# A change to a kernel

A Trainium2 kernel in Tile for eight cores. Each change is traced through the code before it is run; then its result is given, and at the end why.

## The inputs

From the reference program:

~~~python
D_MODEL = 1024
BATCH = 1
SEQ = 512
DEPTH = 1
ATTN_HEADS = 8
ATTN_HEAD_DIM = 64
ATTN_WIDTH = ATTN_HEADS * ATTN_HEAD_DIM
KV_LATENT = 128
IDX_HEADS = 8
IDX_HEAD_DIM = 64
TOPK_MAX = 256
Q_BLOCK = 128
POOL_WINDOWS = (2, 4, 8, 16)
POOL_GROUP = 128
POOL_WIDTH = len(POOL_WINDOWS) * POOL_GROUP
N_EXPERTS = 32
TOP_K_EXPERTS = 4
D_FF = 1024
SWIGLU_LIMIT = 7.0
SWIGLU_ALPHA = 1.702
MOE_BLOCK = 128
DEEPNORM_ALPHA = (2.0 * DEPTH) ** 0.25
DEEPNORM_BETA = (8.0 * DEPTH) ** -0.25
LN_EPS = 1e-5
N_MOD = 6
IN_SIZES = (ATTN_WIDTH, KV_LATENT, IDX_HEADS * IDX_HEAD_DIM, IDX_HEAD_DIM, IDX_HEADS, POOL_WIDTH, 2 * D_MODEL)
IN_COLS = sum(IN_SIZES)
kernel_name = 'hybrid_dsa_pool_moe_deepnorm_block'
_drawn_inputs = setup_float32
def setup_float32(seed: int = 0) -> dict:
    key = jax.random.key(0)
    ks = jax.random.split(key, 24)
    f32 = jnp.float32
    L, D, E, F, R = DEPTH, D_MODEL, N_EXPERTS, D_FF, KV_LATENT
    nrm = lambda k, shape, s: jax.random.normal(k, shape, f32) * s
    return {
        'x': nrm(ks[0], (BATCH, SEQ, D), 1.0),
        'c': nrm(ks[1], (BATCH, D), 1.0),
        'w_ada': nrm(ks[2], (L, D, N_MOD * D), 0.5 * D ** -0.5),
        'b_ada': nrm(ks[3], (L, N_MOD * D), 0.01),
        'w_in': nrm(ks[4], (L, D, IN_COLS), D ** -0.5),
        'kv_norm_g': 1.0 + nrm(ks[5], (L, R), 0.02),
        'w_uk': nrm(ks[6], (L, R, ATTN_HEADS, ATTN_HEAD_DIM), R ** -0.5),
        'w_uv': nrm(ks[7], (L, R, ATTN_HEADS, ATTN_HEAD_DIM), R ** -0.5),
        'w_pool_group': nrm(ks[8], (L, len(POOL_WINDOWS), POOL_GROUP, POOL_GROUP), POOL_GROUP ** -0.5),
        'pool_scale': 1.0 + nrm(ks[9], (L, POOL_WIDTH), 0.02),
        'w_branch_attn': nrm(ks[10], (L, ATTN_WIDTH, D), ATTN_WIDTH ** -0.5),
        'w_branch_pool': nrm(ks[11], (L, POOL_WIDTH, D), POOL_WIDTH ** -0.5),
        'w_out': nrm(ks[12], (L, D, D), D ** -0.5 * DEEPNORM_BETA),
        'ln1_g': 1.0 + nrm(ks[13], (L, D), 0.02),
        'ln1_b': nrm(ks[14], (L, D), 0.02),
        'w_router': nrm(ks[15], (L, D, E), D ** -0.5),
        'b_router': nrm(ks[16], (L, E), 0.01),
        'w_gate_up': nrm(ks[17], (L, E, D, 2 * F), D ** -0.5),
        'b_gate_up': nrm(ks[18], (L, E, 2 * F), 0.01),
        'w_down': nrm(ks[19], (L, E, F, D), F ** -0.5 * DEEPNORM_BETA),
        'b_down': nrm(ks[20], (L, E, D), 0.01),
        'ln2_g': 1.0 + nrm(ks[21], (L, D), 0.02),
        'ln2_b': nrm(ks[22], (L, D), 0.02),
    }
def setup_float32(seed=0):
    import zlib
    import numpy as np
    out = dict(_drawn_inputs(seed))
    spreads = {}
    factors = {'b_ada': 5.966,
     'kv_norm_g': 34.57,
     'pool_scale': 119.619,
     'b_router': 22.889,
     'b_gate_up': 55.741,
     'b_down': 39.512,
     'ln2_g': 21.023,
     'ln2_b': 21.408}
    for name, (base, spread) in spreads.items():
        noise = np.random.default_rng([zlib.crc32(name.encode()), seed]).standard_normal(out[name].shape)
        drawn = base * np.exp(spread * noise) if base else spread * noise
        out[name] = __import__('jax').numpy.asarray(drawn.astype(out[name].dtype))
    for name, factor in factors.items():
        out[name] = (out[name] * factor).astype(out[name].dtype)
    return out
def setup_inputs():
    return {k: jnp.asarray(v).astype(jnp.bfloat16) for k, v in setup_float32(0).items()}
~~~

## The kernel

This version passes the check below. Parts that the changes do not touch are left out, as marked.

~~~python
from concourse import mybir
import concourse.bass as bass
from concourse.dve_ops import TENSOR_ADD_SAT, TENSOR_MUL_SAT
BF = mybir.dt.bfloat16
F32 = mybir.dt.float32
I32 = mybir.dt.int32
ALU = mybir.AluOpType
ACTF = mybir.ActivationFunctionType
GROUPS = [list(range(8))]
ALPHA = 2.0 ** 0.25
EPS = 1e-5
NEG = -1.0e30
# ... lines 13 to 15 left out
def input_shard_spec():
    A = ("core_a", "core_b", "hbm")
    return {
        "w_ada": (None, None, A),
        "w_gate_up": (None, A, None, None),
        "b_gate_up": (None, A, None),
        "w_down": (None, A, None, None),
    }
def kernel(tc, ins, outs):
# ... lines 25 to 30 stand in the diff
        P0 = es.enter_context(tc.sbuf_pool(name="p0", bufs=1))
        PS = es.enter_context(tc.psum_pool(name="ps", bufs=8))
        SA = es.enter_context(tc.sbuf_pool(name="sa", bufs=1))
        WT = es.enter_context(tc.sbuf_pool(name="wt", bufs=1))
        def wt(shape, dt, name, off, bufs=1, tag=None):
            return WT.tile(shape, dt, name=name, tag=tag or name, bufs=bufs, offset=int(off * 1024))
        def ps(shape, dt=F32):
            return PS.tile(shape, dt, name="ps", tag="ps")
        def bc(ap, n):
            return ap.unsqueeze(2).broadcast_to([ap.shape[0], ap.shape[1], n])
        wgu = [None] * 4
        wdn = [None] * 4
        es1 = ExitStack()
        ST = es1.enter_context(tc.sbuf_pool(name="st", bufs=1))
        ET = mybir.EngineType
        wqi = wt([128, 8, 584], BF, "wqi", 0)
# ... lines 47 to 53 stand in the diff
        wada = wt([128, 8, 768], BF, "wada", 19.125)
        wuk = wt([128, 512], BF, "wuk", 79.125)
        wuv = wt([128, 512], BF, "wuv", 80.125)
        wpg = wt([128, 4, 128], BF, "wpg", 81.125)
        cv = P0.tile([8, 128], BF, name="cv")
        vpa = P0.tile([48, 128], BF, name="vpa")
        vp = P0.tile([40, 128], BF, name="vp")
# ... lines 61 to 67 stand in the diff
            d = SP.dma_start(out=out, in_=in_)
            if len(chain) >= depth:
                tc.add_manual_dep(d.ins, chain[-depth].ins.name, sync_dep, reason="bounds the DMA queue ahead of exchanges")
            if after is not None:
                tc.add_manual_dep(d.ins, after.ins.name, sync_dep, reason="keeps the queue free for an exchange")
            chain.append(d)
            return d
        win = ins["w_in"][0].rearrange("(k p) f -> p k f", p=128)
        wad = ins["w_ada"][0].rearrange("(k p) f -> p k f", p=128)
        xv = ins["x"][0].rearrange("(c p) f -> p c f", p=128)
        with tc.manual_schedule(engines={ET.PE, ET.DVE, ET.Activation, ET.Pool, ET.SP}):
            SP.dma_start(out=cv[:], in_=ins["c"][0].rearrange("(k p) -> k p", p=128))
            for h in range(4):
                load(wada[:, 2 * h:2 * h + 2, :], wad[:, 2 * h:2 * h + 2, :])
# ... lines 82 to 116 stand in the diff
            ident = P0.tile([128, 128], BF, name="ident")
            G.memset(ident[:], 0.0)
            G.affine_select(ident[:], ident[:], [[-1, 128]], ALU.not_equal, 1.0, base=0, channel_multiplier=1)
            mall = P0.tile([128, 8, 6], F32, name="mall")
            x1cm = tc.collective(replica_groups=GROUPS, shared_outs=[mall[:]], sems=1)
            x1c = x1cm.__enter__()
            psc = ps([128, 8], BF)
            T.transpose(psc[:], cv[:], ident[0:8, 0:8])
# ... lines 125 to 127 left out
            S.activation(ct[:], c32[:], ACTF.Tanh, scale=0.5)
            V.tensor_scalar(ct[:], ct[:], 1.0, 0.5, op0=ALU.add, op1=ALU.mult)
# ... lines 130 to 144 left out
            qib = ST.tile([128, 4, 2, 128], BF, name="qib")
            V.memset(qib[:], 0.0)
            qb = ST.tile([128, 4, 128], BF, name="qb", tag="qb")
            V.memset(qb[:], 0.0)
            cst = ST.tile([128, 960], BF, name="cst", tag="cst")
            V.memset(cst[:], 0.0)
            xT = ST.tile([128, 8, 528], BF, name="xT", tag="xT")
# ... lines 152 to 157 stand in the diff
                    T.matmul(pmod[:, m, :], wada[:, k, 128 * m:128 * m + 128], chl[:, k, :], start=k == 0, stop=k == 7)
# ... lines 159 to 165 stand in the diff
                G.affine_select(cst[64 * hf:64 * hf + 64, :], cst[64 * hf:64 * hf + 64, :], [[-1, 960]], ALU.is_ge, NEG, base=448, channel_multiplier=1)
            iot_i = ST.tile([128, CAP], I32, name="iot_i", tag="iot_i")
            G.iota(iot_i[:], [[1, CAP]], base=1, channel_multiplier=0)
            iot = P0.tile([128, CAP], F32, name="iot")
            G.tensor_copy(iot[:], iot_i[:])
            G.affine_select(tri[:], tri[:], [[1, 128]], ALU.is_gt, 0.0, base=0, channel_multiplier=-1)
            rci = ST.tile([128, 16], I32, name="rci")
            G.iota(rci[:], [[1, 16]], base=1, channel_multiplier=0)
            x1c.remote_dma_broadcast_einops(mall[:], mown[:], remote_sem=x1c.sems[0], repeat="R p f -> S p R f")
            kpi = ST.tile([33, 512], I32, name="kpi", tag="t3")
            kp = ST.tile([33, 512], BF, name="kp")
# ... lines 177 to 179 left out
            x1c.wait_inc(x1c.sems[0], 16, acquire=[mall[:]])
# ... lines 181 to 183 left out
            V.tensor_copy(hm[:], hms[:, bass.ds(pid, 1)])
            nhm = P0.tile([128, 1], F32, name="nhm")
            V.tensor_scalar(nhm[:], hm[:], -1.0, 1.0, op0=ALU.mult, op1=ALU.add)
            rcf = ST.tile([128, 16], F32, name="rcf")
            V.tensor_copy(rcf[:], rci[:])
            rc = ST.tile([128, 4, 64], F32, name="rc")
            rcd = ST.tile([128, 4, 16], F32, name="rcd")
# ... lines 191 to 193 left out
            for g, w in enumerate((2, 4, 8, 16)):
                V.tensor_scalar(rcd[:, g, :], rcd[:, g, :], nhm[:], float(w), op0=ALU.mult, op1=ALU.add)
            V.reciprocal(rc[:, :, 0:16], rcd[:])
            al = ST.tile([33, 4, 128], BF, name="al")
            for h in range(8):
                V.memset(al[:, h // 2, (h % 2) * 64:(h % 2) * 64 + 64], 2.0 ** -(h + 1))
            for k in range(8):
                pt = ps([128, 512], BF)
                for c in range(4):
                    T.transpose(pt[:, 128 * c:128 * c + 128], xr[:, c, 128 * k:128 * k + 128], ident[:])
                if k % 2:
                    V.tensor_copy(xT[:, k, 16:528], pt[:])
                else:
                    S.copy(xT[:, k, 16:528], pt[:])
            pva = ps([128, 48], BF)
# ... lines 209 to 216 stand in the diff
            V.tensor_scalar(sc1[:], mod[:, 8:16], 1.0, None, op0=ALU.add)
            sh1 = mod[:, 0:8]
            kw32 = SA.tile([128, 8, 64], F32, name="kw32", tag="kw32", offset=38912)
# ... lines 220 to 232 stand in the diff
            hh = ST.tile([128, 8, 80], BF, name="hh")
            S.copy(hh[:], h32[:])
            hl = ST.tile([128, 8, 64], BF, name="hl")
            V.tensor_tensor(hl[:], h32[:, :, 16:80], hh[:, :, 16:80], op=ALU.subtract)
            cw32 = SA.tile([128, 8, 128], F32, name="cw32", tag="cw32", offset=40960)
            G.tensor_tensor(cw32[:], wck[:], bc(sc1[:], 128), op=ALU.mult)
            cwh = SA.tile([128, 8, 128], BF, name="cwh", tag="cwh", offset=28672)
# ... lines 240 to 245 stand in the diff
            kb2 = P0.tile([64, 2], F32, name="kb2")
            V.tensor_copy(kb2[:], pkb[:])
            kb1 = P0.tile([64, 1], F32, name="kb1")
            V.tensor_tensor(kb1[:], kb2[:, 0:1], kb2[:, 1:2], op=ALU.add)
            pk = ps([128, 512])
            for i, w in enumerate((kwh, kwl)):
                for k in range(8):
                    T.matmul(pk[:], w[:, k].rearrange("p a b -> p (a b)"), xT[:, k, 16:528], start=(i == 0 and k == 0), stop=(i == 1 and k == 7))
            pkd = ps([128, 1])
# ... lines 255 to 262 stand in the diff
                    T.matmul(pq[:, g, :], wqi[:, k, 128 * g:128 + 128 * g], hh[:, k, 16:80], start=k == 0, stop=False)
                    T.matmul(pq[:, g, :], wqi[:, k, 128 * g:128 + 128 * g], hl[:, k, :], start=False, stop=k == 7)
            pw = ps([64, 8])
            for k in range(8):
                T.matmul(pw[:], hh[:, k, 16:80], wqi[:, k, 576:584], start=k == 0, stop=False)
                T.matmul(pw[:], hl[:, k, :], wqi[:, k, 576:584], start=False, stop=k == 7)
            kih = ST.tile([128, 512], BF, name="kih", tag="kih")
            V.tensor_scalar(kih[:], pk[:], kb[:], None, op0=ALU.add)
            kil = ST.tile([128, 512], BF, name="kil", tag="kil")
# ... lines 272 to 278 stand in the diff
            pw2 = ps([128, 8])
            T.matmul(pw2[:], ddt[0:64, :], wi64[:], start=True, stop=True)
            wi = P0.tile([128, 4], F32, name="wi")
            for hf in range(2):
                r = slice(64 * hf, 64 * hf + 64)
                S.copy(wi[r, :], pw2[r, :].rearrange("p (g t) -> p g t", t=2)[:, :, hf])
            acc = ST.tile([128, 512], F32, name="acc", tag="t4")
            for g in range(4):
                pd = ps([128, 512])
                T.matmul(pd[:], qib[:, g, 0, :], kih[:], start=True, stop=False)
                T.matmul(pd[:], qib[:, g, 1, :], kih[:], start=False, stop=False)
                T.matmul(pd[:], qib[:, g, 0, :], kil[:], start=False, stop=True)
                if g == 0:
                    V.tensor_scalar(acc[:], pd[:], 0.0, wi[:, 0:1], op0=ALU.max, op1=ALU.mult)
                else:
# ... lines 294 to 299 stand in the diff
            V.tensor_tensor(scr[:], psc2[:], cau[:], op=ALU.add)
# ... lines 301 to 307 stand in the diff
        mx = P0.tile([128, 8], F32, name="mx")
        selb = ST.tile([128, 512], BF, name="selb", tag="t1")
        for r in range(16):
            V.max(mx[:], scr[:])
            V.match_replace(scr[:], mx[:], scr[:], REPL)
        V.tensor_scalar(selb[:], scr[:], -2.0e38, NEG, op0=ALU.is_gt, op1=ALU.mult)
        pv = ps([128, 40], BF)
        T.transpose(pv[:, 0:NV], vp[0:NV, :], ident[0:NV, 0:NV])
        vT = P0.tile([128, 40], F32, name="vT")
        S.copy(vT[:, 0:NV], pv[:, 0:NV])
        def vcol(nm, n):
            return vT[:, vec[nm]:vec[nm] + n]
        shb = SA.tile([128, 8, 2, 128], BF, name="shb", tag="shb", offset=22016)
        G.tensor_copy(shb[:], shl[:].unsqueeze(3).broadcast_to([128, 8, 2, 128]))
        pc = ps([128, 4, 128])
        for c in range(4):
            for k in range(8):
                xc = xT[:, k, 16 + 128 * c:144 + 128 * c]
                T.matmul(pc[:, c, :], xc, cwh[:, k, :], start=k == 0, stop=False)
                T.matmul(pc[:, c, :], xc, cwl[:, k, :], start=False, stop=False)
# ... lines 328 to 333 stand in the diff
                T.matmul(pu[:, g, :], wu[:, k, 128 * g:128 * g + 128], hh[:, k, :], start=k == 0, stop=k == 7)
        csq = ST.tile([128, 4, 128], BF, name="csq", tag="t10")
        ssq = P0.tile([128, 4], F32, name="ssq")
        for c in range(4):
            S.activation(csq[:, c, :], pc[:, c, :], ACTF.Square, accum_out=ssq[:, c:c + 1])
        mhalf = P0.tile([128, 4], F32, name="mhalf")
        G.memset(mhalf[:], -0.5)
        G.tensor_scalar(ssq[:], ssq[:], 1.0 / 128.0, EPS, op0=ALU.mult, op1=ALU.add)
        G.tensor_tensor(ssq[:], ssq[:], mhalf[:], op=ALU.pow)
        u32 = ST.tile([128, 4, 80], F32, name="u32")
        S.copy(u32[:], pu[:])
        puk = ps([128, 512], BF)
        for g in range(4):
            T.transpose(puk[:, 128 * g:128 * g + 128], wuk[:, 128 * g:128 * g + 128], ident[:])
        pqq = ps([128, 4, 64])
        for g in range(4):
            for k in range(8):
                T.matmul(pqq[:, g, :], wq[:, k, 128 * g:128 * g + 128], hh[:, k, 16:80], start=k == 0, stop=k == 7)
        ck = ST.tile([128, 4, 128], BF, name="ck")
        for c in range(4):
            S.activation(ck[:, c, :], pc[:, c, :], ACTF.Copy, scale=ssq[:, c:c + 1])
        ukT = ST.tile([128, 512], BF, name="ukT", tag="kil")
        S.copy(ukT[:], puk[:])
        for hf in range(2):
            r = slice(64 * hf, 64 * hf + 64)
            S.copy(qb[r, :, r], pqq[r, :, :])
        pck = ps([128, 512], BF)
        for c in range(4):
            T.transpose(pck[:, 128 * c:128 * c + 128], ck[:, c, :], ident[:])
        pql = ps([128, 512])
        for g in range(4):
            T.matmul(pql[:, 128 * g:128 * g + 128], ukT[:, 128 * g:128 * g + 128], qb[:, g, :], start=True, stop=True)
        ckT = ST.tile([128, 512], BF, name="ckT")
# ... lines 367 to 372 stand in the diff
            cur = u32[:, g, :]
            n = 80
            st = 1
            while st < w:
                nx = ST.tile([128, 80], F32, name=f"pw{g}_{st}", tag=f"pw{st}")
                G.tensor_tensor(nx[:, 0:n - st], cur[:, st:n], cur[:, 0:n - st], op=ALU.add)
# ... lines 379 to 381 left out
            pm = ST.tile([128, 64], F32, name=f"pm{g}", tag="pm")
            G.tensor_tensor(pm[:], cur[:, n - 64:n], rc[:, g, :], op=ALU.mult)
            G.tensor_tensor(poo[:, g, :], pm[:], u32[:, g, 16:80], op=ALU.subtract)
        pls = []
        for g in range(4):
            pl = ps([128, 512])
            T.matmul(pl[:], ql[:, 128 * g:128 * g + 128], ckT[:], start=True, stop=False)
# ... lines 389 to 401 stand in the diff
        yp = ST.tile([128, 4, 64], BF, name="yp")
        for g in range(4):
            S.activation(yp[:, g, :], pyp[:, g, :], ACTF.Copy, scale=vcol("pool_scale", 4)[:, g:g + 1])
        sc2 = P0.tile([128, 8], F32, name="sc2")
        G.tensor_scalar(sc2[:], mod[:, 32:40], 1.0, None, op0=ALU.add)
# ... lines 407 to 409 left out
        G.tensor_tensor(hA[:], vcol("ln1_g", 8), sc2[:], op=ALU.mult)
        hB = P0.tile([128, 8], F32, name="hB")
        G.tensor_tensor(hB[:], vcol("ln1_b", 8), sc2[:], op=ALU.mult)
        G.tensor_tensor(hB[:], hB[:], mod[:, 24:32], op=ALU.add)
        axo = wt([128, 8, 64], F32, "axo", 31.125)
        G.tensor_scalar(axo[:], xo[:, :, 16:80], ALPHA, None, op0=ALU.mult)
        sm = P0.tile([128, 4], F32, name="sm")
        rs = P0.tile([128, 4], F32, name="rs")
        pp2 = ST.tile([128, 2, 4, 512], BF, name="pp2", tag="xT")
# ... lines 419 to 421 left out
        S.activation(dum[:], epst[:], ACTF.Exp)
        for g in range(4):
            T.matmul(pls[g][:], ident[:], selb[:], start=False, stop=True)
        for g in range(4):
            V.tensor_reduce(mxg[:, g:g + 1], pls[g][:], axis=mybir.AxisListType.X, op=ALU.max, negate=True)
            S.activation(pr[:, g, :], pls[g][:], ACTF.Exp, bias=mxg[:, g:g + 1], accum_out=sm[:, g:g + 1])
        pbp = ps([128, 8, 64])
        for j in range(8):
            for k in range(4):
                T.matmul(pbp[:, j, :], wbp[:, k, 128 * j:128 * j + 128], yp[:, k, :], start=k == 0, stop=k == 3)
# ... lines 432 to 437 stand in the diff
        T.transpose(pbt[:], bgu[:], ident[0:64, 0:64])
        bT = P0.tile([128, 4, 16], F32, name="bT")
        S.copy(bT[:].rearrange("p a b -> p (a b)"), pbt[:])
        G.tensor_scalar(bT[:, :, 8:16], bT[:, :, 8:16], 1.0, None, op0=ALU.add)
# ... lines 442 to 445 left out
        for g in range(4):
            for c in range(4):
                T.transpose(pps[c][:, 128 * g:128 * g + 128], pr[:, g, 128 * c:128 * c + 128], ident[:])
        for c in range(4):
            (V.tensor_copy if c % 2 else S.copy)(prT[:, c, :], pps[c][:])
        ol = ST.tile([128, 512], BF, name="ol", tag="t10")
        ya = ST.tile([128, 4, 64], BF, name="ya")
        for hf in range(2):
# ... lines 454 to 457 left out
            if hf:
                S.activation(ol[:, cs], pol[:], ACTF.Copy, scale=vcol("kv_norm_g", 1))
            else:
                V.tensor_scalar(ol[:, cs], pol[:], vcol("kv_norm_g", 1), None, op0=ALU.mult)
        for hf in range(2):
            pya = ps([128, 2, 128])
            for gg in range(2):
                g = 2 * hf + gg
                T.matmul(pya[:, gg, :], wuv[:, 128 * g:128 * g + 128], ol[:, 128 * g:128 * g + 128], start=True, stop=True)
            cp = S.copy if hf else V.tensor_copy
            cp(ya[0:64, 2 * hf:2 * hf + 2, :], pya[0:64, :, 0:64])
            cp(ya[64:128, 2 * hf:2 * hf + 2, :], pya[64:128, :, 64:128])
        S.activation(dum[:], epst[:], ACTF.Sqrt)
        ma = ST.tile([128, 8, 64], F32, name="ma", tag="t8")
        mix = wt([128, 8, 64], BF, "mix", 17.125)
        for hf in range(2):
            js = slice(4 * hf, 4 * hf + 4)
            pba = ps([128, 4, 64])
            for j in range(4 * hf, 4 * hf + 4):
                for k in range(4):
                    T.matmul(pba[:, j % 4, :], wba[:, k, 128 * j:128 * j + 128], ya[:, k, :], start=k == 0, stop=k == 3)
            V.scalar_tensor_tensor(ma[:, js, :], gt[:, js, :], 1.0, pba[:], op0=ALU.add, op1=ALU.mult)
            V.tensor_tensor(mix[:, js, :], ma[:, js, :], mp[:, js, :], op=ALU.add)
        es1.close()
        wo = wt([128, 8, 1024], BF, "wo", 0)
# ... lines 483 to 488 stand in the diff
            gv = ins["w_gate_up"][0, e].rearrange("(k p) f -> p k f", p=128)
            dv = ins["w_down"][0, e].rearrange("(k p) f -> p k f", p=128)
            for c in (0, 2, 1, 3):
                for h in range(2):
# ... lines 493 to 496 left out
            for o, i_ in todo[part]:
                load(o, i_, after=after)
                after = None
        load_expert(0, SA.tile([128, 8, 2048], BF, name="wguA", tag="wguA", offset=0), SA.tile([128, 8, 1024], BF, name="wdnA", tag="wdnA", offset=32768))
        load_expert(1, wt([128, 8, 2048], BF, "wguC", 35.125), wt([128, 8, 1024], BF, "wdnC", 67.125), part=slice(0, 6))
        SB = es.enter_context(tc.sbuf_pool(name="sb", bufs=1, reuse_waits="tile"))
        def warm(n):
            pdm = ps([128, 512])
            for i in range(n):
                T.matmul(pdm[:], ident[:], hot, start=True, stop=True)
        def layernorm_T(psum_half, gain, base, zz, zs, out, then=None):
            pst = ps([128, 128])
            halves = [psum_half(0), psum_half(1)]
            for hf in range(2):
                js = slice(4 * hf, 4 * hf + 4)
                if gain is None:
                    V.tensor_tensor(zz[:, js, :], halves[hf], base[:, js, :], op=ALU.add)
                else:
                    V.tensor_tensor(zz[:, js, :], halves[hf], bc(gain[:, js], 64), op=ALU.mult)
                    V.tensor_tensor(zz[:, js, :], zz[:, js, :], base[:, js, :], op=ALU.add)
                S.copy(zs[:, js, 0, :], zz[:, js, :])
# ... lines 518 to 525 left out
            V.tensor_scalar(vr[:], vr[:], 0.0, EPS, op0=ALU.max, op1=ALU.add)
            S.activation(vr[:], vr[:], ACTF.Sqrt)
            V.tensor_tensor(out, zz[:], st[:, 0, :].unsqueeze(1).broadcast_to([128, 8, 64]), op=ALU.subtract)
            V.reciprocal(vr[:], vr[:])
            for hf in range(2):
                js = slice(4 * hf, 4 * hf + 4)
                V.tensor_tensor(out[:, js, :], out[:, js, :], vr[:].unsqueeze(1).broadcast_to([128, 4, 64]), op=ALU.mult)
# ... lines 533 to 540 left out
        hot = ones[:].unsqueeze(1).broadcast_to([128, 4, 128])
        zz = wt([128, 8, 64], F32, "zz", 19.125)
        zs = wt([128, 8, 2, 64], BF, "zs", 21.125)
        nT = wt([128, 8, 64], F32, "nT", 23.125)
        h2 = wt([128, 8, 64], F32, "h2", 25.125)
        h2b = wt([128, 8, 64], BF, "h2b", 27.125)
        h2l = wt([128, 8, 64], BF, "h2l", 30.125)
        h2o = wt([64, 1024], BF, "h2o", 28.125)
        def to_h2(hf):
            for kk in range(2):
                k = 4 * hf + kk
                S.activation(h2[:, k, :], nT[:, k, :], ACTF.Identity, scale=hA[:, k:k + 1], bias=hB[:, k:k + 1])
                k += 2
                V.tensor_scalar(h2[:, k, :], nT[:, k, :], hA[:, k:k + 1], hB[:, k:k + 1], op0=ALU.mult, op1=ALU.add)
            S.copy(h2b[:, 4 * hf:4 * hf + 2, :], h2[:, 4 * hf:4 * hf + 2, :])
# ... lines 556 to 558 left out
        for hf in range(2):
            ph = ps([64, 512], BF)
            for k in range(4):
                T.transpose(ph[:, 128 * k:128 * k + 128], h2b[:, 4 * hf + k, :], ident[:])
            (S.copy if hf else V.tensor_copy)(h2o[:, 512 * hf:512 * hf + 512], ph[:])
        x2c.remote_dma_broadcast_einops(hall[:], h2o[:], remote_sem=x2c.sems[0], repeat="R (c i) d -> S (R i) c d", sizes={"c": 4, "i": 16})
        S.activation(dum[:], epst[:], ACTF.Exp)
        V.tensor_tensor(h2l[:], h2[:], h2b[:], op=ALU.subtract)
        prt = ps([64, 32])
        for k in range(8):
            T.matmul(prt[:], h2b[:, k, :], wr[:, k, :], start=k == 0, stop=False)
        for k in range(8):
            T.matmul(prt[:], h2l[:, k, :], wr[:, k, :], start=False, stop=k == 7)
        warm(4)
        lgt = P0.tile([64, 32], F32, name="lgt")
        V.tensor_tensor(lgt[:], prt[:], brb[:], op=ALU.add)
# ... lines 575 to 582 left out
        S.activation(ex[:], lgt[:], ACTF.Exp, bias=nm1[:])
        V.scalar_tensor_tensor(ex[:], lw[:], -2.0e38, ex[:], op0=ALU.is_lt, op1=ALU.mult)
        sg = P0.tile([64, 1], F32, name="sg")
        V.tensor_reduce(sg[:], ex[:], axis=mybir.AxisListType.X, op=ALU.add)
# ... lines 587 to 589 left out
        x2c.remote_dma_broadcast_einops(gall[:], go[:], remote_sem=x2c.sems[1], repeat="R (c i) d -> S (R i) c d", sizes={"c": 4, "i": 16})
        pgt_ = ps([32, 64], BF)
        T.transpose(pgt_[:], go[:], ident[0:64, 0:64])
        goT = P0.tile([32, 64], BF, name="goT")
        goi = S.copy(goT[:], pgt_[:])
# ... lines 595 to 601 stand in the diff
        S.copy(bs[:], pbd[:])
        G.tensor_tensor(bs[:], bs[:], bc(mod[:, 40:48], 64), op=ALU.mult)
        G.tensor_tensor(x1[:], nT[:], bc(vcol("ln1_g", 8), 64), op=ALU.mult)
        G.tensor_tensor(x1[:], x1[:], bc(vcol("ln1_b", 8), 64), op=ALU.add)
        G.tensor_scalar(x1[:], x1[:], ALPHA, None, op0=ALU.mult)
        G.tensor_tensor(bs[:], bs[:], x1[:], op=ALU.add)
        x2c.wait_inc(x2c.sems[1], 16, acquire=[gall[:]])
        x2c.wait_inc(x2c.sems[0], 16, acquire=[hall[:]])
        x2cm.__exit__(None, None, None)
        mk = P0.tile([128, 4, 4], BF, name="mk")
        gown = gall[:, :, bass.ds(pid * 4, 4)]
# ... lines 613 to 615 left out
        load_expert(2, SB.tile([128, 8, 2048], BF, name="wguB", tag="wguB", offset=0), SB.tile([128, 8, 1024], BF, name="wdnB", tag="wdnB", offset=32768), after=gowi)
# ... lines 617 to 621 left out
        V.scalar_tensor_tensor(pos[:], ppos[:], 1.0, mk[:], op0=ALU.add, op1=ALU.mult)
        mo_off = [0.0]
        mo_tags = {}
        def mo(shape, dt, name, tag=None, bufs=1):
# ... lines 626 to 635 left out
            return wt(shape, dt, name, mo_tags[tag], bufs=bufs, tag=tag)
# ... lines 637 to 656 left out
        def gather(e, sel):
            tr, vr, ar = T.shape_register(e), V.shape_register(e), S.shape_register(e)
            xe = mo([128, 8, STEP], BF, f"xe{e}", tag="xe", bufs=2)
            for q in range(4):
                px = ps([128, 2, STEP])
                for kk in range(2):
                    k = 2 * q + kk
                    for c in range(4):
# ... lines 665 to 667 left out
                        T.matmul(o, hall[:, c, 128 * k:128 * k + 128], i_, start=c == 0, stop=c == 3)
# ... lines 669 to 671 left out
                else:
                    S.activation(o.shape_from_register(ar), i_.shape_from_register(ar), ACTF.Copy) if e else S.copy(o, i_)
            return xe
        def swi_in(e, q, pgt, pln):
            g_, s_, l_ = [mo([128, 2, STEP], BF, f"{nm}{e}_{q}", tag=nm + "_", bufs=2) for nm in "gsl"]
            vr, vb, ar = V.shape_register(e), V.shape_register(4 + e), S.shape_register(e)
            for dst, src, col, hi, lo in ((g_, pgt, 2 * q, 7.0, -MULBIG), (l_, pln, 8 + 2 * q, 8.0, -6.0)):
                b = bT[:, e, col:col + 2].unsqueeze(2).broadcast_to([128, 2, CAP])
                V.custom_op(TENSOR_ADD_SAT, out=dst[:, :, 0:CAP].shape_from_register(vr), in0=src[:, :, 0:CAP].shape_from_register(vr), in1=b.shape_from_register(vb), s0=hi, s1=lo)
                if dst is g_:
                    S.activation(s_[:, :, 0:CAP].shape_from_register(ar), g_[:, :, 0:CAP].shape_from_register(ar), ACTF.Sigmoid, scale=1.702)
# ... lines 683 to 705 left out
        def down(e, act):
            tr, vr, v8, ar, a4 = T.shape_register(e), V.shape_register(e), V.shape_register(8 + e), S.shape_register(e), S.shape_register(8 + e)
            for q in range(4):
# ... lines 709 to 713 left out
                o, i_ = yE[q // 2][:, 2 * (q % 2):2 * (q % 2) + 2, :], py[:, :, 0:CAP]
                if q % 2:
                    V.tensor_copy(o.shape_from_register(v8), i_.shape_from_register(vr))
                    dv = slice(0, CAP) if e == 0 else bass.ds(vbase[e - 1], CAP)
# ... lines 718 to 728 left out
        def sel_t(sg_, b, selT):
            pt = ps([128, 512], BF)
            for c in range(4):
                T.transpose(pt[:, 128 * c:128 * c + 128], sg_[:, c, 128 * b:128 * b + 128], ident[:])
            o, i_ = selT.rearrange("p (r c i) -> p c r i", r=8, c=4), pt[:].rearrange("p (c r i) -> p c r i", c=4, r=8)
            (V.tensor_copy if b % 2 else S.copy)(o, i_)
        def y_t(b, hf):
            pty = ps([128, 512], BF)
            for jj in range(4):
                i_ = yT[hf][:, jj, 128 * b:128 * b + 128]
                if b:
                    T.matmul(pty[:, 128 * jj:128 * jj + 128].shape_from_register(T.shape_register(8 + b)), i_, ident[:].shape_from_register(T.shape_register(8 + b)), is_transpose=True)
                else:
                    T.transpose(pty[:, 128 * jj:128 * jj + 128], i_, ident[:])
# ... lines 743 to 746 left out
            else:
                r = S.shape_register(12 + b)
                S.activation(o.shape_from_register(r), i_.shape_from_register(r), ACTF.Copy) if b else S.copy(o, i_)
        def scatter(k, dst):
# ... lines 751 to 760 left out
            else:
                S.activation(o, i_, ACTF.Copy, scale=g2[:, k:k + 1])
# ... lines 763 to 765 left out
        def slow_block(e, base, wg_, wd_, yacc):
            sel = sb([128, 4, CAP], BF, f"sel{e}_{base}", tag="sel")
            sg_ = sb([128, 4, 128], BF, f"selg{e}_{base}", tag="selg")
            for c in range(4):
                V.tensor_scalar(sel[:, c, 0:128], iot[:, 0:128], float(base), pos[:, c, e:e + 1], op0=ALU.add, op1=ALU.is_equal)
# ... lines 771 to 773 left out
            for k in range(8):
                px = ps([128, 128])
                for c in range(4):
                    T.matmul(px[:], hall[:, c, 128 * k:128 * k + 128], sel[:, c, 0:128], start=c == 0, stop=c == 3)
                S.copy(xe[:, k, 0:128], px[:])
            for j in range(8):
# ... lines 780 to 787 left out
                V.tensor_scalar(g_, pgt[:], bT[:, e, j:j + 1], 7.0, op0=ALU.add, op1=ALU.min)
                S.activation(s_, g_, ACTF.Sigmoid, scale=1.702)
                V.tensor_scalar(l_, pln[:], bT[:, e, 8 + j:9 + j], 8.0, op0=ALU.add, op1=ALU.min)
# ... lines 791 to 793 left out
            for hf in range(2):
# ... lines 795 to 797 left out
                S.copy(y[:, 512 * hf:512 * hf + 512], py[:])
            selT = sb([128, 512], BF, f"selT{e}_{base}", tag="selT0")
            sel_t(sg_, 0, selT[:])
            for k in range(8):
                pyf = ps([128, 512])
                T.matmul(pyf[:], ident[:], yacc[:, k, :], start=True, stop=False)
                T.matmul(pyf[:], y[:, 128 * k:128 * k + 128], selT[:], start=False, stop=True)
                S.copy(yacc[:, k, :], pyf[:])
        if True:
# ... lines 807 to 829 left out
            for e in range(1, 4):
                V.tensor_tensor(bsf[:, e:e + 1], bsf[:, e - 1:e], cnf[:, e:e + 1], op=ALU.add)
# ... lines 832 to 834 left out
            V.tensor_scalar(nbf[:], nbf[:], 1.0, None, op0=ALU.add)
# ... lines 836 to 842 left out
            sg = gated_select()
            act0 = gate_up(0, xe0)
            act1 = gate_up(1, xe1)
            xe2 = gather(2, sel)
            sel = one_hot(3)
# ... lines 848 to 854 stand in the diff
            xe3 = gather(3, sel)
            down(1, act1)
            ysrc = wt([128, 2, 8, 4, 64], BF, "ysrc", 35.125)
            yrcv = wt([128, 2, 8, 256], BF, "yrcv", 35.125 + 8)
            x3cm = tc.collective(replica_groups=GROUPS, shared_outs=[yrcv[:]], sems=2)
# ... lines 860 to 875 left out
            S.activation(dum[:], epst[:], ACTF.Sqrt)
# ... lines 877 to 881 left out
            for hf in range(2):
                x3c.remote_dma_broadcast_einops(yrcv[:, hf], ysrc[:, hf].rearrange("p r k t -> p (r k t)"), remote_sem=x3c.sems[hf], rearrange="R p (S f) -> S p R f", sizes={"S": 8})
            for hf in range(2):
                x3c.wait_inc(x3c.sems[hf], 16, acquire=[yrcv[:, hf]])
            x3cm.__exit__(None, None, None)
            def pys_half(hf):
                p = ps([128, 4, 64])
                for r in range(8):
                    T.matmul(p[:].rearrange("p a b -> p (a b)"), ident[:], yrcv[:, hf, r, :], start=r == 0, stop=r == 7)
                return p[:]
            z2 = wt([128, 8, 64], F32, "z2", 35.125 + 16)
            def tail(sfx, halves, base):
                oall = [wt([128, 4, 512], BF, f"oall{hf}{sfx}", 35.125 + 32 + 4 * hf, tag=f"oall{hf}") for hf in range(2)]
                x4cm = tc.collective(replica_groups=GROUPS, shared_outs=[oall[0][:], oall[1][:]], sems=2)
                x4c = x4cm.__enter__()
                zs2 = wt([128, 8, 2, 64], BF, "zs2" + sfx, 35.125 + 19, tag="zs2")
                n2 = wt([128, 8, 64], F32, "n2" + sfx, 35.125 + 21, tag="n2")
                o2 = wt([128, 8, 64], BF, "o2" + sfx, 35.125 + 24, tag="o2")
                lg2, lb2 = vcol("ln2_g", 8), vcol("ln2_b", 8)
                oo = [wt([64, 512], BF, f"oo{hf}{sfx}", 35.125 + 25 + hf, tag=f"oo{hf}") for hf in range(2)]
                def affine(hf):
                    for kk in (0, 2, 1, 3):
                        k = 4 * hf + kk
                        o, i_ = o2[:, k, :].rearrange("p (c i) -> p i c", c=4), n2[:, k, :].rearrange("p (i c) -> p i c", c=4)
                        if kk < 2:
                            S.activation(o, i_, ACTF.Identity, scale=lg2[:, k:k + 1], bias=lb2[:, k:k + 1])
                        else:
                            V.tensor_scalar(o, i_, lg2[:, k:k + 1], lb2[:, k:k + 1], op0=ALU.mult, op1=ALU.add)
                layernorm_T(halves, None, base, z2, zs2, n2[:], affine)
                for hf in range(2):
                    po = ps([64, 512], BF)
                    for k in range(4):
                        T.transpose(po[:, 128 * k:128 * k + 128], o2[:, 4 * hf + k, :], ident[:])
                    (S.copy if hf else V.tensor_copy)(oo[hf][:], po[:])
                    x4c.remote_dma_broadcast_einops(oall[hf][:], oo[hf][:], remote_sem=x4c.sems[hf], repeat="R (c i) d -> S (R i) c d", sizes={"c": 4, "i": 16})
                ov = outs[0][0].rearrange("(p c) d -> p c d", c=4)
                for hf in range(2):
                    x4c.wait_inc(x4c.sems[hf], 16, acquire=[oall[hf][:]])
                x4cm.__exit__(None, None, None)
                for hf in range(2):
                    SP.dma_start(out=ov[:, :, 512 * hf:512 * hf + 512], in_=oall[hf][:])
            tail("", pys_half, bs)
            mka = P0.tile([128, 4, 32], BF, name="mka")
            V.tensor_scalar(mka[:], gall[:], 0.0, None, op0=ALU.is_gt)
# ... lines 926 to 934 left out
            with tc.If(cmx[0] > CAP):
                yacc = wt([128, 8, 512], BF, "yacc", 35.125 + 36)
                G.memset(yacc[:], 0.0)
                for e in range(4):
                    with tc.If(cnt[e] > CAP):
                        wg_ = SA.tile([128, 8, 2048], BF, name=f"wguS{e}", tag="wguA", offset=0)
                        wd_ = SA.tile([128, 8, 1024], BF, name=f"wdnS{e}", tag="wdnA", offset=32768)
                        SP.dma_start(out=wg_[:], in_=ins["w_gate_up"][0, e].rearrange("(k p) f -> p k f", p=128))
                        SP.dma_start(out=wd_[:], in_=ins["w_down"][0, e].rearrange("(k p) f -> p k f", p=128))
# ... lines 944 to 951 left out
                with tc.collective(replica_groups=GROUPS, shared_outs=[yrl[:]], sems=1) as x5c:
                    x5c.remote_dma_broadcast_einops(yrl[:], ysl[:].rearrange("p r k t -> p (r k t)"), remote_sem=x5c.sems[0], rearrange="R p (S f) -> S p R f", sizes={"S": 8})
                    x5c.wait_inc(x5c.sems[0], 16, acquire=[yrl[:]])
                pex = ps([128, 8, 64])
                for r in range(8):
                    T.matmul(pex[:].rearrange("p a b -> p (a b)"), ident[:], yrl[:, r, :], start=r == 0, stop=r == 7)
                ex2 = SB.tile([128, 8, 64], F32, name="ex2", tag="ex2", offset=1024 * 36)
                V.tensor_tensor(ex2[:], pex[:], bc(g2, 64), op=ALU.mult)
                tail("s", lambda hf: ex2[:, 4 * hf:4 * hf + 4, :], z2)
        t1b.__exit__(None, None, None)
~~~

## The check

Each version is built for the chip and then run in the instruction-level simulator with its race detector on. The run must end, and the outputs must be finite and agree with the reference within bounds. A version can fail by a data race, a semaphore race, a deadlock, NaN or inf, wrong values, a read of memory that it has not written, or a refusal by the build. The simulator fills memory that was never written with NaN and refuses most reads of bytes that still belong to an earlier tile. Tile gives a tile its slot at its first write; tiles of one tag take their slots in the order in which the code first writes them, while other ready work may be reordered; a deadlock over slots is found when the kernel is built.

## Change 1, to the kernel above

~~~diff
--- before.py
+++ after.py
@@ -25,6 +25,7 @@
     nc = tc.nc
     V, S, G, T, SP = nc.vector, nc.scalar, nc.gpsimd, nc.tensor, nc.sync
     pid = V.partition_id()
+    spid = SP.partition_id()
     from contextlib import ExitStack
     es = ExitStack()
     with es:
@@ -47,7 +48,9 @@
         wck = wt([128, 8, 128], BF, "wck", 9.125)
         wq = wt([128, 8, 512], BF, "wq", 11.125)
         wu = wt([128, 8, 512], BF, "wu", 39.125)
-        wg = wt([128, 8, 2048], BF, "wg", 47.125)
+        wgp = wt([128, 8, 256], BF, "wgp", 47.125)
+        wgs = wt([128, 8, 256], BF, "wgs", 51.125)
+        gts = wt([128, 8, 2, 64], BF, "gts", 55.125)
         wba = wt([128, 4, 1024], BF, "wba", 19.125)
         wbp = wt([128, 4, 1024], BF, "wbp", 27.125)
         xr = wt([128, 4, 1024], BF, "xr", 31.125)
@@ -61,7 +64,6 @@
         brb = P0.tile([64, 32], BF, name="brb")
         wr = P0.tile([128, 8, 32], BF, name="wr")
         bgu = P0.tile([64, 128], BF, name="bgu")
-        bdn = P0.tile([32, 1024], BF, name="bdn")
         sync_dep = mybir.DependencyInfo(mybir.DependencyClass.Sync, mybir.DependencyReason.DATA)
         chain = []
         def load(out, in_, depth=3, after=None):
@@ -82,35 +84,6 @@
             S.dma_start(out=vpa[:], in_=ins["b_ada"][0].rearrange("(k p) -> k p", p=128))
             for h in range(2):
                 load(xr[:, 2 * h:2 * h + 2, :], xv[:, 2 * h:2 * h + 2, :])
-            for h in range(2):
-                load(wqi[:, 4 * h:4 * h + 4, :], win[:, 4 * h:4 * h + 4, 640:1224])
-            load(wck[:], win[:, :, 512:640])
-            r0 = 0
-            vec = {}
-            for nm, n in (("ln1_g", 8), ("ln1_b", 8), ("ln2_g", 8), ("ln2_b", 8), ("pool_scale", 4), ("kv_norm_g", 1)):
-                SP.dma_start(out=vp[r0:r0 + n, :], in_=ins[nm][0].rearrange("(k p) -> k p", p=128))
-                vec[nm] = r0
-                r0 += n
-            NV = r0
-            for h in range(2):
-                load(wq[:, 4 * h:4 * h + 4, :], win[:, 4 * h:4 * h + 4, 0:512])
-            load(wuk[:], ins["w_uk"][0].rearrange("r h d -> r (h d)"))
-            for h in range(2):
-                load(wu[:, 4 * h:4 * h + 4, :], win[:, 4 * h:4 * h + 4, 1224:1736])
-            load(wpg[:], ins["w_pool_group"][0].rearrange("g c d -> c g d"))
-            load(wuv[:], ins["w_uv"][0].rearrange("r h d -> r (h d)"))
-            for h in range(8):
-                load(wg[:, h, :], win[:, h, 1736:3784])
-            wbav = ins["w_branch_attn"][0].rearrange("(k p) f -> p k f", p=128)
-            wbpv = ins["w_branch_pool"][0].rearrange("(k p) f -> p k f", p=128)
-            for h in range(2):
-                load(wbp[:, 2 * h:2 * h + 2, :], wbpv[:, 2 * h:2 * h + 2, :])
-            for h in range(2):
-                load(wba[:, 2 * h:2 * h + 2, :], wbav[:, 2 * h:2 * h + 2, :])
-            SP.dma_start(out=brb[:], in_=ins["b_router"][0].partition_broadcast(64))
-            SP.dma_start(out=wr[:], in_=ins["w_router"][0].rearrange("(k p) f -> p k f", p=128))
-            SP.dma_start(out=bgu[:], in_=ins["b_gate_up"][0].rearrange("e (c p) -> (e c) p", p=128))
-            SP.dma_start(out=bdn[:], in_=ins["b_down"][0])
             dum = P0.tile([128, 1], F32, name="dum")
             V.memset(dum[:], 0.0)
             S.activation(dum[:], dum[:], ACTF.Tanh)
@@ -152,6 +125,11 @@
             V.memset(xT[:, :, 0:16], 0.0)
             tri = P0.tile([128, 128], BF, name="tri")
             V.memset(tri[:], 1.0)
+            def warm0(n):
+                pdm = ps([128, 512])
+                for i in range(n):
+                    T.matmul(pdm[:], ident[:], ident[:].unsqueeze(1).broadcast_to([128, 4, 128]), start=True, stop=True)
+            warm0(11)
             pmod = ps([128, 6, 2])
             for m in range(6):
                 for k in range(8):
@@ -159,7 +137,34 @@
             mown = P0.tile([128, 6], F32, name="mown")
             mtmp = P0.tile([128, 6, 2], F32, name="mtmp")
             V.tensor_copy(mtmp[:], pmod[:])
-            V.tensor_tensor(mown[:], mtmp[:, :, 0], mtmp[:, :, 1], op=ALU.add)
+            mown_i = V.tensor_tensor(mown[:], mtmp[:, :, 0], mtmp[:, :, 1], op=ALU.add)
+            for h in range(2):
+                load(wqi[:, 4 * h:4 * h + 4, :], win[:, 4 * h:4 * h + 4, 640:1224], after=None if h else mown_i)
+            load(wck[:], win[:, :, 512:640])
+            r0 = 0
+            vec = {}
+            for nm, n in (("ln1_g", 8), ("ln1_b", 8), ("ln2_g", 8), ("ln2_b", 8), ("pool_scale", 4), ("kv_norm_g", 1)):
+                SP.dma_start(out=vp[r0:r0 + n, :], in_=ins[nm][0].rearrange("(k p) -> k p", p=128))
+                vec[nm] = r0
+                r0 += n
+            NV = r0
+            load(wgp[:], win[:, :, bass.ds(spid * 256 + 1736, 256)])
+            for h in range(2):
+                load(wq[:, 4 * h:4 * h + 4, :], win[:, 4 * h:4 * h + 4, 0:512])
+            load(wuk[:], ins["w_uk"][0].rearrange("r h d -> r (h d)"))
+            for h in range(2):
+                load(wu[:, 4 * h:4 * h + 4, :], win[:, 4 * h:4 * h + 4, 1224:1736])
+            load(wpg[:], ins["w_pool_group"][0].rearrange("g c d -> c g d"))
+            load(wuv[:], ins["w_uv"][0].rearrange("r h d -> r (h d)"))
+            wbav = ins["w_branch_attn"][0].rearrange("(k p) f -> p k f", p=128)
+            wbpv = ins["w_branch_pool"][0].rearrange("(k p) f -> p k f", p=128)
+            for h in range(2):
+                load(wbp[:, 2 * h:2 * h + 2, :], wbpv[:, 2 * h:2 * h + 2, :])
+            for h in range(2):
+                load(wba[:, 2 * h:2 * h + 2, :], wbav[:, 2 * h:2 * h + 2, :])
+            SP.dma_start(out=brb[:], in_=ins["b_router"][0].partition_broadcast(64))
+            SP.dma_start(out=wr[:], in_=ins["w_router"][0].rearrange("(k p) f -> p k f", p=128))
+            SP.dma_start(out=bgu[:], in_=ins["b_gate_up"][0].rearrange("e (c p) -> (e c) p", p=128))
             for b in (0, 64, -64):
                 G.affine_select(ddt[:], ddt[:], [[-1, 128]], ALU.not_equal, 1.0, base=b, channel_multiplier=1)
             for hf in range(2):
@@ -209,8 +214,6 @@
             T.transpose(pva[:], vpa[:], ident[0:48, 0:48])
             bada = P0.tile([128, 48], F32, name="bada")
             V.tensor_copy(bada[:], pva[:])
-            xo = ST.tile([128, 8, 80], BF, name="xo")
-            V.tensor_copy(xo[:], xT[:, :, bass.ds(pid * 64, 80)])
             mod = P0.tile([128, 48], F32, name="mod")
             V.tensor_tensor(mod[:], mall[:].rearrange("p r f -> p (r f)"), bada[:], op=ALU.add)
             sc1 = P0.tile([128, 8], F32, name="sc1")
@@ -220,13 +223,15 @@
             V.tensor_tensor(kw32[:], wqi[:, :, 512:576], bc(sc1[:], 64), op=ALU.mult)
             kwh = SA.tile([128, 8, 2, 64], BF, name="kwh", tag="kwh", offset=34816)
             kwl = SA.tile([128, 8, 2, 64], BF, name="kwl", tag="kwl", offset=36864)
-            for d in range(2):
-                S.copy(kwh[:, :, d, :], kw32[:])
+            S.copy(kwh[:, :, 0, :], kw32[:])
+            V.tensor_copy(kwh[:, :, 1, :], kw32[:])
             shl = P0.tile([128, 8, 2], BF, name="shl")
             V.tensor_copy(shl[:, :, 0], sh1)
             V.tensor_tensor(shl[:, :, 1], sh1, shl[:, :, 0], op=ALU.subtract)
             V.tensor_tensor(kwl[:, :, 0, :], kw32[:], kwh[:, :, 0, :], op=ALU.subtract)
             V.tensor_copy(kwl[:, :, 1, :], kwl[:, :, 0, :])
+            xo = ST.tile([128, 8, 80], BF, name="xo")
+            V.tensor_copy(xo[:], xT[:, :, bass.ds(pid * 64, 80)])
             h32 = SA.tile([128, 8, 80], F32, name="h32", tag="h32", offset=26112)
             V.tensor_tensor(h32[:], xo[:], bc(sc1[:], 80), op=ALU.mult)
             V.tensor_tensor(h32[:], h32[:], bc(sh1, 80), op=ALU.add)
@@ -240,6 +245,8 @@
             cwl = SA.tile([128, 8, 128], BF, name="cwl", tag="cwl", offset=30720)
             S.copy(cwh[:], cw32[:])
             G.tensor_tensor(cwl[:], cw32[:], cwh[:], op=ALU.subtract)
+            G.tensor_tensor(wgs[:], wgp[:], bc(sc1[:], 256), op=ALU.mult)
+            warm0(5)
             pkb = ps([64, 2])
             for k in range(8):
                 T.matmul(pkb[:], wqi[:, k, 512:576], shl[:, k, :], start=k == 0, stop=k == 7)
@@ -255,8 +262,6 @@
             T.matmul(pkd[:], ddt[0:64, :], kb1[:], start=True, stop=True)
             kb = P0.tile([128, 1], F32, name="kb")
             V.tensor_copy(kb[:], pkd[:])
-            cau = ST.tile([128, 512], BF, name="cau")
-            V.tensor_copy(cau[:], cst[:, bass.ds(448 - pid * 64, 512)])
             pq = ps([128, 4, 64])
             for g in range(4):
                 for k in range(8):
@@ -272,7 +277,7 @@
             V.scalar_tensor_tensor(kil[:], pk[:], kb[:], kih[:], op0=ALU.add, op1=ALU.subtract)
             for hf in range(2):
                 r = slice(64 * hf, 64 * hf + 64)
-                V.tensor_copy(qib[r, :, 0, r], pq[r, :, :])
+                S.copy(qib[r, :, 0, r], pq[r, :, :])
                 V.tensor_tensor(qib[r, :, 1, r], pq[r, :, :], qib[r, :, 0, r], op=ALU.subtract)
             wi64 = P0.tile([64, 8], F32, name="wi64")
             S.copy(wi64[:], pw[:])
@@ -294,6 +299,8 @@
                     rl = ST.tile([128, 512], F32, name="rl", tag="rl", bufs=2)
                     S.activation(rl[:], pd[:], ACTF.Relu)
                     V.scalar_tensor_tensor(acc[:], rl[:], wi[:, g:g + 1], acc[:], op0=ALU.mult, op1=ALU.add)
+            cau = ST.tile([128, 512], BF, name="cau")
+            V.tensor_copy(cau[:], cst[:, bass.ds(448 - pid * 64, 512)])
             psc2 = ps([128, 512])
             T.matmul(psc2[:], ddt[:], acc[:], start=True, stop=True)
             scr = ST.tile([128, 512], F32, name="scr", tag="t5")
@@ -301,7 +308,8 @@
         tc.no_sync_barrier()
         hall = P0.tile([128, 4, 1024], BF, name="hall")
         gall = P0.tile([128, 4, 32], BF, name="gall")
-        x2cm = tc.collective(replica_groups=GROUPS, shared_outs=[hall[:], gall[:]], sems=2)
+        gt = P0.tile([128, 16, 64], BF, name="gt")
+        x2cm = tc.collective(replica_groups=GROUPS, shared_outs=[hall[:], gall[:], gt[:]], sems=3)
         x2c = x2cm.__enter__()
         t1b = tc.manual_schedule(engines={ET.PE, ET.DVE, ET.Activation, ET.Pool})
         t1b.__enter__()
@@ -328,6 +336,19 @@
             for k in range(8):
                 for i in range(2):
                     T.matmul(pc[:, c, :], shb[:, k, i, :], wck[:, k, :], start=False, stop=k == 7 and i == 1)
+        pgb = ps([128, 2, 2])
+        for c in range(2):
+            for k in range(8):
+                T.matmul(pgb[:, c, :], wgp[:, k, 128 * c:128 * c + 128], shl[:, k, :], start=k == 0, stop=k == 7)
+        gb2 = P0.tile([128, 2, 2], F32, name="gb2")
+        S.activation(gb2[:], pgb[:], ACTF.Copy, scale=0.5)
+        gbh = P0.tile([128, 2], F32, name="gbh")
+        G.tensor_tensor(gbh[:], gb2[:, :, 0], gb2[:, :, 1], op=ALU.add)
+        for c in range(2):
+            pg = ps([128, 512])
+            for k in range(8):
+                T.matmul(pg[:], wgs[:, k, 128 * c:128 * c + 128], xT[:, k, 16:528], start=k == 0, stop=k == 7)
+            S.activation(gts[:, :, c, :], pg[:].rearrange("p (r t) -> p r t", r=8), ACTF.Tanh, scale=0.5, bias=gbh[:, c:c + 1])
         pu = ps([128, 4, 80])
         for g in range(4):
             for k in range(8):
@@ -367,6 +388,7 @@
         S.activation(ckT[:], pck[:], ACTF.Copy, scale=vcol("kv_norm_g", 1))
         ql = ST.tile([128, 512], BF, name="ql", tag="kih")
         S.activation(ql[:], pql[:], ACTF.Copy, scale=0.125)
+        x2c.remote_dma_broadcast_einops(gt[:].rearrange("p (r c) t -> p r (c t)", r=8), gts[:].rearrange("p r c t -> p (r c t)"), remote_sem=x2c.sems[2], rearrange="R p (S f) -> S p R f", sizes={"S": 8})
         G.tensor_scalar(u32[:, :, 0:16], u32[:, :, 0:16], hm[:], None, op0=ALU.mult)
         poo = ST.tile([128, 4, 64], BF, name="poo")
         for g, w in enumerate((2, 4, 8, 16)):
@@ -389,13 +411,6 @@
             T.matmul(pl[:], al[:, g, :], kp[:], start=False, stop=False)
             T.matmul(pl[:], ident[:], cau[:], start=False, stop=False)
             pls.append(pl)
-        gt = ST.tile([128, 16, 64], BF, name="gt", tag="cst")
-        for hf in range(2):
-            pg = ps([128, 8, 64])
-            for j in range(8):
-                for k in range(8):
-                    T.matmul(pg[:, j, :], wg[:, k, 1024 * hf + 128 * j:1024 * hf + 128 * j + 128], hh[:, k, 16:80], start=k == 0, stop=k == 7)
-            S.activation(gt[:, 8 * hf:8 * hf + 8, :], pg[:], ACTF.Tanh, scale=0.5)
         pyp = ps([128, 4, 64])
         for g in range(4):
             T.matmul(pyp[:, g, :], wpg[:, g, :], poo[:, g, :], start=True, stop=True)
@@ -432,6 +447,7 @@
         mp = ST.tile([128, 8, 64], F32, name="mp", tag="t7")
         bp = ST.tile([128, 8, 64], F32, name="bp", tag="t8")
         S.copy(bp[:], pbp[:])
+        x2c.wait_inc(x2c.sems[2], 16, acquire=[gt[:]])
         G.tensor_tensor(mp[:], gt[:, 8:16, :], bp[:], op=ALU.mult)
         G.tensor_tensor(mp[:], mp[:], bp[:], op=ALU.add)
         pbt = ps([128, 64], BF)
@@ -483,6 +499,9 @@
         wov = ins["w_out"][0].rearrange("(k p) f -> p k f", p=128)
         for h in range(4):
             load(wo[:, 2 * h:2 * h + 2, :], wov[:, 2 * h:2 * h + 2, :])
+        bdn = [wt([32, 512], BF, f"bdn{i}", 16.125 + 2 * i) for i in range(2)]
+        for i in range(2):
+            SP.dma_start(out=bdn[i][:], in_=ins["b_down"][0][:, 512 * i:512 * i + 512])
         def load_expert(e, a, b, after=None, part=slice(0, 12)):
             wgu[e], wdn[e] = a, b
             todo = []
@@ -595,7 +614,7 @@
         load_expert(1, wgu[1], wdn[1], after=goi, part=slice(6, 12))
         pbd = ps([128, 8, 64])
         for j in range(8):
-            T.matmul(pbd[:, j, :], bdn[:, 128 * j:128 * j + 128], goT[:], start=True, stop=True)
+            T.matmul(pbd[:, j, :], bdn[j // 4][:, 128 * (j % 4):128 * (j % 4) + 128], goT[:], start=True, stop=True)
         warm(4)
         x1 = wt([128, 8, 64], F32, "x1", 33.125)
         bs = P0.tile([128, 8, 64], F32, name="bs")
@@ -848,7 +867,7 @@
             _, vbase = nc.values_load_multi_w_load_instructions(bsi[0:1, 0:3], engines=[ET.DVE], min_val=1, max_val=3 * CAP, skip_runtime_bounds_check_because="sums of clamped counts")
             yE = [wt([128, 4, CAP], BF, f"yE{hf}", 35.125 + 16 + 1.5 * hf) for hf in range(2)]
             for hf in range(2):
-                G.memset(yE[hf][:], 0.0)
+                V.memset(yE[hf][:], 0.0)
             down(0, act0)
             load_expert(3, SA.tile([128, 8, 2048], BF, name="wguA2", tag="wguA", offset=0), SA.tile([128, 8, 1024], BF, name="wdnA2", tag="wdnA", offset=32768))
             act2 = gate_up(2, xe2)
~~~

### Trace

1. Hunks in order.
 - `spid = SP.partition_id()` is new.
 - WT: `wg` (47.125 KiB, 32 KiB) becomes `wgp` 47.125, `wgs` 51.125 and `gts` 55.125.
 - `bdn` leaves P0.
 - The SP weight loads move after `mown_i`, the first gated on it; `wgp` is loaded from a register offset.
 - `warm0` is added (PE, one ps slot per call).
 - `xo` and `cau` are written later.
 - One `kwh` copy goes to V, one `qib` copy to S.
 - `wgs` is formed on G.
 - `gt` moves from ST tag cst to P0 and becomes a third shared output; `x2c` has 3 semaphores.
 - New gate matmuls use `pgb` and two `pg`, then an exchange on `sems[2]`; the old gate loop goes.
 - A `wait_inc` precedes the `mp` multiply.
 - `bdn` becomes two WT tiles, and the `pbd` index changes.
 - The `yE` memset moves from G to V.

2. WT bytes. `wgp` is 8·256·2 = 4096 B, 47.125 to 51.125. `wgs` ends at 55.125. `gts` is 8·2·64·2 = 2048 B and ends at 57.125. `wu` ends at 47.125 and `wuk` starts at 79.125. Each `bdn` half is 512·2 = 1 KiB: 16.125 to 17.125 and 18.125 to 19.125. `wo` ends at 16, `mix` holds 17.125 to 18.125, `zz` starts at 19.125. No live neighbours overlap. P0 trades 2 KiB of `bdn` for 2 KiB of `gt`, plus the small `gb2` and `gbh`. The growth is negligible.

3. Can the register slice leave `w_in`? Core 0 reads columns 1736 to 1991, core 7 reads 3528 to 3783. IN_COLS is 512+128+512+64+8+512+2048 = 3784, so the last slice ends exactly there. `w_in` is absent from `input_shard_spec`, so each core has all columns. The register belongs to SP, which issues the DMA.

4. Do the delayed loads form a cycle on SP? The wqi load waits on `mown_i`, which needs `pmod`, hence `wada` and `chl` (from `cv`); those DMAs stand earlier on SP. `xr` does too. The later `wbp` load covers 27.125 to 35.125, over `wada` and `xr`, so it waits for `pmod` and the xr transposes; the printed transposes need only `xr`, `ident` and ps slots. After it come only `brb`, `wr` and `bgu`. The chain edge points three loads back. The first printed reads of moved data, `kw32` for `wqi` and `vp` in the `pv` transpose, come later in the code. Lines 130 to 144 are left out.

5. `warm0`: `ident` [128,128] broadcast to [128,4,128] gives 512 fp32 columns, one bank, each matmul with start and stop. `ident` is written by G earlier. Nobody reads `pdm`; its slot frees after the last matmul.

6. Moved copies. `xo` is now written just before its first reader `h32`, on the same engine, after all `xT` writes. `cau` is written before the `scr` add that reads it and before `T.matmul(pl[:], ident[:], cau[:]...)`; `cst` has no new holder of its tag. `kwl` reads `kwh[:, :, 0, :]` from S and `qib[r, :, 0, r]` crosses from S to V. Both are tile accesses, so Tile places the semaphores, and it also serialises the S and V reads of the `pq` bank. G reads only SBUF in `wgs`, `gbh`: legal, since `gb2` is first brought out by S.

7. Gate arithmetic. With h = x·sc1 + sh1, the half argument is 0.5·(wgp·sc1)ᵀx + 0.5·wgpᵀsh1. `pg` supplies the first product from `wgs` and `xT[:, k, 16:528]`, the tanh scale supplies 0.5. `gb2` holds half of the high and low shift products, and `gbh` adds them. So the bias is halved once. Rounding the scaled weight to bf16 replaces rounding h to bf16, an error of like size.

8. PSUM flags: `pgb` c=0 finishes k=7 before c=1 starts with k=0, so clearing the bank's bits spoils no open sum, in line with the Trainium skill's PSUM page. Each `pg` fills one bank with 512 columns.

9. Slots: can PE and ACT block each other? In this stretch `pc`, `pgb`, `pg`, `pg`, `pu`, `puk`, `pqq` are seven tiles, eight with `pv`. PE can write all eight without any release among them. ACT copies `pv`, then `pgb`; G adds `gbh`; ACT runs two tanh; then Square on `pc`. G's earlier `shb`, needed by `pc`, precedes `gbh`. All edges point back in the code. Closed by `G.tensor_tensor(gbh[:]...)` standing ahead of both tanh.

10. Layout of the exchange. Sender R writes `gts[:, r, c, :]`, tokens 64r to 64r+63. Destination S receives f = 128 elements (c,t) into `gt` at row R. Row 2R+c is columns 256R+128c, i.e. block j = 2R+c. Middle case: j=8 is sender 4, c=0, columns 1024 on, the pool half read as `gt[:, 8:16, :]`; j=15 is sender 7, c=1. Receiver S owns xT columns 16+64S, matching `xo`. Source is 1024 elements, destination [128,8,128]: the shapes agree.

11. Semaphore 2: one exchange and one wait of 16 use it; the two other exchanges use 0 and 1. The same einops form waits 16 per semaphore in `x3c`. Could all cores wait before sending? The send stands before the pool windows, the wait after `bp`, so every core reaches its send first. `gt` in P0 has no earlier owner to hold up readiness.

12. Is `gt` read too early? G's `mp` follows `x2c.wait_inc(x2c.sems[2], 16, acquire=[gt[:]])`, and V's `ma` reads the same acquired tile. These reads occur while the collective is still open, unlike the later printed ones. The acquire names the whole tile; what `__exit__` adds is not printed, and no line forbids this.

13. Does a reuse overwrite `gts` during the send? `wguC` covers 35.125 to 67.125 and its load is coded after the send. The send is an accessor of `gts`, so the release must follow it; SP waiting there blocks no peer's entry. `wgp` and `wgs` are released by matmuls.

14. `bdn`: the DMAs overwrite `wq`, last read by `pqq`, earlier. j=3 uses half 0 at 384 to 511, j=4 half 1 at 0, j=7 half 1 at 384. The [32,128] stationary matches `goT` [32,64].

15. `yE` at 51.125 lies inside `wguC`. V's memset waits for `gate_up(1)`, coded earlier, whose own V work also precedes the memset. bf16 zero into SBUF is legal on V, and `down(0)` follows.

16. No printed fault remains. The riskiest access is the multiply on `gt` inside the open collective, covered by the `wait_inc` with `acquire=[gt[:]]`; next is the reuse of `gts`, covered by the tile release. The forecast is a pass, with residual doubt in those two places.

Verdict before the run: it passes the check (chance of passing: 80 in 100).

### Result

The version passed the check.

## Why change 1 passed

A near version deadlocked:

~~~text
concourse.bass_interp.DeadlockException: Deadlock detected!
Tile bdn0_133 (needed by I-278, InstDMACopy from kernel.py::170) is waiting for a slot of tag 'bdn0' (without tag= or offset=, a tile's tag is its name) of pool 'wt' (bufs=1); live tiles on the bytes of that tag's free slots: wq_115.
If tiles on the same bytes must be live at the same time, give one of them other bytes, for example with offset= or a larger ring window.
Core 0, ins I-279, InstDMACopy from kernel.py::170 deadlocked waiting for instruction I-278, InstDMACopy from kernel.py::170 to start in instruction I-279
[cut]
~~~

From that version to this one:

~~~diff
--- before.py
+++ after.py
@@ -65,5 +65,4 @@
         wr = P0.tile([128, 8, 32], BF, name="wr")
         bgu = P0.tile([64, 128], BF, name="bgu")
-        bdn = [wt([32, 512], BF, f"bdn{i}", 16.125 + 2 * i) for i in range(2)]
         sync_dep = mybir.DependencyInfo(mybir.DependencyClass.Sync, mybir.DependencyReason.DATA)
         chain = []
@@ -167,6 +166,4 @@
             SP.dma_start(out=wr[:], in_=ins["w_router"][0].rearrange("(k p) f -> p k f", p=128))
             SP.dma_start(out=bgu[:], in_=ins["b_gate_up"][0].rearrange("e (c p) -> (e c) p", p=128))
-            for i in range(2):
-                SP.dma_start(out=bdn[i][:], in_=ins["b_down"][0][:, 512 * i:512 * i + 512])
             for b in (0, 64, -64):
                 G.affine_select(ddt[:], ddt[:], [[-1, 128]], ALU.not_equal, 1.0, base=b, channel_multiplier=1)
@@ -503,4 +500,7 @@
         for h in range(4):
             load(wo[:, 2 * h:2 * h + 2, :], wov[:, 2 * h:2 * h + 2, :])
+        bdn = [wt([32, 512], BF, f"bdn{i}", 16.125 + 2 * i) for i in range(2)]
+        for i in range(2):
+            SP.dma_start(out=bdn[i][:], in_=ins["b_down"][0][:, 512 * i:512 * i + 512])
         def load_expert(e, a, b, after=None, part=slice(0, 12)):
             wgu[e], wdn[e] = a, b
~~~

The place that could most easily break is the new home of `bdn`. `wq` starts at 11.125 and takes 8·512·2 = 8 KiB, so it ends at 19.125. The `bdn` halves, 16.125 to 17.125 and 18.125 to 19.125, both lie inside it.

The code keeps this right by placing `SP.dma_start(out=bdn[i][:], ...)` after `es1.close()` and the `wo` loads. The last reader of `wq`, `T.matmul(pqq[:, g, :], wq[:, k, ...`, is coded far earlier, so its release needs nothing from these DMAs.

The near version issued the same DMAs right after `bgu`, inside the first `manual_schedule`, whose engines include `ET.SP`. The `pqq` matmuls come after that block and `tc.no_sync_barrier()`. A tile takes its slot at its first write, so that write needed a slot whose last reader was coded behind that barrier. The message says so: `bdn0_133`, needed by I-278, waits for a slot, with `wq_115` live on its bytes; I-279 then waits for I-278 to start. That the barrier kept `pqq` behind is likely: the `wbp` load is also coded ahead of transposes that read `xr` on its bytes, but in the same block, and it passes. The message does not name that reader.

The rule comes from the message and the slot-at-first-write fact. In the kernel before the change, `bdn` sat in `P0` on its own bytes.

On a chip. No chip run of this version is shown, and a pass in the simulator leaves that open.

The trace in hindsight. Step 14 decided it: "The DMAs overwrite `wq`, last read by `pqq`, earlier" is the order that the near version lacked. Step 16 ranked `gt` and `gts` as riskier and did not name `bdn`.

Step 4 is false in "After it come only `brb`, `wr` and `bgu`": the first `wbp` load is followed by a second one and two `wba` loads before those three. `wba` overwrites 19.125 to 27.125 of `wada`, so the closure still stands.

Step 13 is false in "`wgp` and `wgs` are released by matmuls": `wgp` is also read by `G.tensor_tensor(wgs[:], wgp[:], ...)`.

Step 4 met left-out lines. Step 12 left `__exit__` open; the pass settles that doubt and the `gts` reuse for the simulator only.

To carry over. When a load is given a byte range that an earlier tile still holds, find that tile's last reader and check that it is not coded behind a barrier that follows the load's first write. A reader coded later in the same manually ordered block can still come first, as the `xr` transposes do before the `wbp` load.
